# Transformer block with gated delta-rule, stick-breaking attention, short convolution and MLP

A Trainium2 kernel in Tile, and a series of changes to it. Each change is traced through the code, then its result is given.

The kernel keeps activations transposed, with features on partitions and 512 tokens along the free dimension, and splits float32 operands into a high and a low float32r part, so that `gemm` sums three matmuls per weight tile in one of three `mm` PSUM banks. `wload` brings weights in on `nc.sync` and splits them on Scalar and Vector in four-slot rings named `raw`, `whi` and `wlo`. Six gated delta-rule heads go through `gdn_in`, `gdn_base` (the inverse of a triangular matrix) and `gdn_scan` (four chunks of 128 tokens), interleaved with `sc_group` and `gdn_gate`; then six stick-breaking attention heads, the output projection, the MLP and the final norm follow. The pools `gdn` and `sbp` are opened one after the other inside `ph`, while `per` lasts for the whole kernel. Semaphores between engines are generated from the accesses to each tile, and a tile's slot is reused after its last access.

## The inputs

The reference program's inputs, by name, type and shape:

~~~text
x: float32 [1, 512, 2048]
norm1_w: float32 [1, 2048]
w_in: float32 [1, 2048, 6924]
sc_conv_w: float32 [1, 3, 512]
gdn_conv_w: float32 [1, 4, 2304]
gdn_a_log: float32 [1, 6]
gdn_dt_bias: float32 [1, 6]
gdn_norm_w: float32 [1, 128]
w_out: float32 [1, 2048, 2048]
norm2_w: float32 [1, 2048]
w_up: float32 [1, 2048, 8192]
w_down: float32 [1, 8192, 2048]
final_norm_w: float32 [2048]
~~~

## The kernel

This version passes the check below.

~~~python
import math
from contextlib import ExitStack
import numpy as np
import concourse.bacc as bacc
import concourse.bass as bass
import concourse.tile as tile
from concourse import mybir
from concourse.bass_utils import run_bass_kernel_spmd
from concourse.masks import make_identity
F32 = mybir.dt.float32
F32R = mybir.dt.float32r
AF = mybir.ActivationFunctionType
ALU = mybir.AluOpType
P = 128
T = 512
NB = T // P
D = 2048
KT = D // P
NH = 6
NG = 4
FF = 8192
EPS = 1e-6
NEG = -30000.0
SCALE = P ** -0.5
CHUNK_KT = 4
FBLK = 8
ORDER = [10, 11, 12, 6, 7, 8, 9, 0, 1, 2, 3, 13, 4, 14, 5, 15]
MMB = 3
WPRIO = 400
CPRIO = 2000
C_N1, C_N2, C_NF = 0, 16, 32
C_SCW = 48
C_GCW = C_SCW + 12
C_AL = C_GCW + 72
C_DT = C_AL + 6
C_NW = C_DT + 6
C_END = C_NW + 1
SB_COLS = {0: (0, 512), 1: (512, 384), 3: (896, 128), 2: (1024, 256)}
SB_TOT = 1280
def trunk(ctx, tc, xT, wv1, wv2, wa, wo, wu, wd, vec, out, dbg=None):
    nc = tc.nc
    V, S, G, PE = nc.vector, nc.scalar, nc.gpsimd, nc.tensor
    per = ctx.enter_context(tc.tile_pool(name="per", bufs=1))
    ps = ctx.enter_context(tc.tile_pool(name="ps", bufs=1, space=bass.MemoryType.PSUM))
    dr = ctx.enter_context(tc.tile_pool(name="dr", bufs=1, space=bass.MemoryType.DRAM))
    nc.scalar.preload_act_table_set("natural_log_exp_and_others")
    pool_of = {}
    def mmps():
        return ps.tile([P, 512], F32, name="mm", tag="mm", bufs=MMB)
    def xps(tag):
        pool, bufs = pool_of[tag]
        return pool.tile([P, 512], F32, name=tag, tag=tag, bufs=bufs)
    def psum_pool(name, **tags):
        cm = tc.tile_pool(name=name, bufs=1, space=bass.MemoryType.PSUM, reuse_waits="tile")
        pool = cm.__enter__()
        for t, n in tags.items():
            pool_of[t] = (pool, n)
        return cm
    def tmp(n=512):
        return per.tile([P, n], F32, name="tmp", tag="tmp", bufs=4)
    def big():
        return per.tile([P, 2, 512], F32R, name="big", tag="big", bufs=16)
    def f32t(shape, name):
        return per.tile(shape, F32, name=name)
    def wload(src, n):
        with tc.high_priority(WPRIO):
            raw = per.tile([P, 512], F32, name="raw", tag="raw", bufs=4)
            nc.sync.dma_start(out=raw[:, :n], in_=src)
            hi = per.tile([P, 512], F32R, name="whi", tag="whi", bufs=4)
            lo = per.tile([P, 512], F32R, name="wlo", tag="wlo", bufs=4)
            S.copy(out=hi[:, :n], in_=raw[:, :n])
            V.tensor_tensor(out=lo[:, :n], in0=raw[:, :n], in1=hi[:, :n].bitcast(F32), op=ALU.subtract)
        return hi, lo
    def mm3(p, lh, ll, rh, rl, first, last):
        PE.matmul(p, lhsT=lh, rhs=rh, start=first, stop=False)
        PE.matmul(p, lhsT=lh, rhs=rl, start=False, stop=False)
        PE.matmul(p, lhsT=ll, rhs=rh, start=False, stop=last)
    def gemm(src, acts, ts=slice(0, T)):
        p = mmps()[:, :ts.stop - ts.start]
        nk = len(acts)
        for c in range(0, nk, CHUNK_KT):
            hi, lo = wload(src[:, c:c + CHUNK_KT, :].rearrange("p k f -> p (k f)"), CHUNK_KT * P)
            for k in range(CHUNK_KT):
                s = slice(k * P, (k + 1) * P)
                a = acts[c + k]
                mm3(p, hi[:, s], lo[:, s], a[:, 0, ts], a[:, 1, ts], c + k == 0, c + k == nk - 1)
        return p
    def silu(x, s):
        S.activation(out=s, in_=x, func=AF.Abs)
        S.activation(out=s, in_=s, func=AF.Exp, scale=-1.0)
        S.activation(out=s, in_=s, func=AF.Ln, bias=1.0)
        V.scalar_tensor_tensor(out=s, in0=x, scalar=0.0, in1=s, op0=ALU.min, op1=ALU.subtract)
        S.activation(out=s, in_=s, func=AF.Exp)
        G.tensor_tensor(out=x, in0=x, in1=s, op=ALU.mult)
    def rsqrt_exp(o, i, scale, bias):
        S.activation(out=o, in_=i, func=AF.Ln, scale=scale, bias=eps_c)
        if bias is None:
            S.activation(out=o, in_=o, func=AF.Exp, scale=-0.5)
        else:
            S.activation(out=o, in_=o, func=AF.Exp, scale=-0.5, bias=bias)
    vc = f32t([P, C_END], "vc")
    nc.sync.dma_start(out=vc, in_=vec)
    eps_c = f32t([P, 1], "eps_c")
    V.memset(eps_c, EPS)
    lns_c = f32t([P, 1], "lns_c")
    V.memset(lns_c, math.log(SCALE))
    ones = f32t([P, P], "ones")
    V.memset(ones, 1.0)
    def col(c):
        return vc[:, c:c + 1]
    ph = tc.tile_pool(name="ph", bufs=1, reuse_waits="tile")
    ph_pool = ph.__enter__()
    def pt(shape, name, tag=None, bufs=1, dt=F32):
        return ph_pool.tile(shape, dt, name=name, tag=tag or name, bufs=bufs)
    ident = pt([P, P], "ident")
    make_identity(nc, ident)
    onesR = pt([P, P], "onesR", dt=F32R)
    S.copy(out=onesR, in_=ones)
    U32 = pt([P, P], "U32")
    G.affine_select(out=U32, in_=ones, compare_op=ALU.is_ge, fill=0.0, base=0,
                    pattern=[[1, P]], channel_multiplier=-1)
    SL32 = pt([P, P], "SL32")
    G.affine_select(out=SL32, in_=ones, compare_op=ALU.is_gt, fill=0.0, base=0,
                    pattern=[[-1, P]], channel_multiplier=1)
    SLR = pt([P, P], "SLR", dt=F32R)
    S.copy(out=SLR, in_=SL32)
    xw = []
    acc = per.tile([P, 512], F32, name="acc", tag="acc")
    pp0 = psum_pool("ps_v", v=4, r=1)
    v1p = [xps("v") for _ in range(NB)]
    for k in range(KT):
        xr = per.tile([P, 512], F32, name="xr", tag="xr", bufs=3)
        nc.sync.dma_start(out=xr, in_=xT[:, k, :])
        a = big()
        w = col(C_N1 + k)
        S.activation(out=a[:, 0], in_=xr, func=AF.Copy, scale=w)
        V.scalar_tensor_tensor(out=a[:, 1], in0=xr, scalar=w, in1=a[:, 0].bitcast(F32),
                               op0=ALU.mult, op1=ALU.subtract)
        hi, lo = wload(wv1[:, k, :], 268)
        for b in range(NB):
            s = slice(b * P, (b + 1) * P)
            mm3x = v1p[b][:, :268]
            PE.matmul(mm3x, lhsT=a[:, 0, s], rhs=hi[:, :268], start=k == 0, stop=False)
            PE.matmul(mm3x, lhsT=a[:, 0, s], rhs=lo[:, :268], start=False, stop=False)
            PE.matmul(mm3x, lhsT=a[:, 1, s], rhs=hi[:, :268], start=False, stop=k == KT - 1)
        if k == 0:
            S.activation(out=acc, in_=xr, func=AF.Square)
        else:
            sq = tmp()
            S.activation(out=sq, in_=xr, func=AF.Square)
            G.tensor_tensor(out=acc, in0=acc, in1=sq, op=ALU.add)
        xw.append(a)
    R = pt([P, 512], "R")
    p = xps("r")
    PE.matmul(p, lhsT=ones, rhs=acc, start=True, stop=True)
    rsqrt_exp(R, p, 1.0 / D, None)
    rtok = pt([P, NB], "rtok")
    p = xps("r")
    for b in range(NB):
        PE.matmul(p[:, b * P:(b + 1) * P], lhsT=acc[:, b * P:(b + 1) * P], rhs=ones, start=True, stop=True)
    rsqrt_exp(rtok, p.rearrange("p (b f) -> p b f", b=NB)[:, :, 0], 1.0 / D, None)
    rtoks = pt([P, NB], "rtoks")
    S.mul(out=rtoks, in_=rtok, mul=SCALE)
    def v_evac(src_of_blk, pool):
        hl = pool.tile([P, 2, NB, 256], F32R, name="vhl", bufs=2)
        v3 = pool.tile([P, 256], F32, name="v3", bufs=2)
        for b in range(NB):
            src = src_of_blk(b)
            S.activation(out=hl[:, 0, b], in_=src, func=AF.Copy, scale=rtok[:, b:b + 1])
            V.scalar_tensor_tensor(out=hl[:, 1, b], in0=src, scalar=rtok[:, b:b + 1],
                                   in1=hl[:, 0, b].bitcast(F32), op0=ALU.mult, op1=ALU.subtract)
            if b == NB - 1:
                S.activation(out=v3, in_=src, func=AF.Copy, scale=rtok[:, b:b + 1])
        return hl, v3
    vt = [None] * 3
    ab = pt([P, NB, 12], "ab")
    for b in range(NB):
        V.tensor_scalar(out=ab[:, b], in0=v1p[b][:, 256:268], scalar1=rtok[:, b:b + 1], scalar2=None, op0=ALU.mult)
    vd = dr.tile([P, NB, 256], F32, name="vd")
    for c in range(2):
        t = tmp()
        for b in (2 * c, 2 * c + 1):
            S.activation(out=t[:, (b % 2) * 256:(b % 2) * 256 + 256], in_=v1p[b][:, :256], func=AF.Copy,
                         scale=rtok[:, b:b + 1])
        nc.sync.dma_start(out=vd[:, 2 * c:2 * c + 2].rearrange("p b f -> p (b f)"), in_=t)
    def v_load():
        hl = sp_pool.tile([P, 2, NB, 256], F32R, name="vhl", bufs=2)
        v3 = sp_pool.tile([P, 256], F32, name="v3", bufs=2)
        for c in range(2):
            t = tmp()
            nc.sync.dma_start(out=t, in_=vd[:, 2 * c:2 * c + 2].rearrange("p b f -> p (b f)"))
            o = hl[:, :, 2 * c:2 * c + 2].rearrange("p w b f -> p w (b f)")
            S.copy(out=o[:, 0], in_=t)
            V.tensor_tensor(out=o[:, 1], in0=t, in1=o[:, 0].bitcast(F32), op=ALU.subtract)
            if c == 1:
                S.copy(out=v3, in_=t[:, 256:512])
        vt[0] = (hl, v3)
    def v_stage(i):
        pp = [mmps(), mmps()]
        for c in range(0, KT, 2):
            hi, lo = wload(wv2[i - 1][:, c:c + 2, :].rearrange("p k f -> p (k f)"), 512)
            for kk in range(2):
                k = c + kk
                ws = slice(kk * 256, kk * 256 + 256)
                for b in range(NB):
                    s = slice(b * P, (b + 1) * P)
                    o = pp[b // 2][:, (b % 2) * 256:(b % 2) * 256 + 256]
                    PE.matmul(o, lhsT=xw[k][:, 0, s], rhs=hi[:, ws], start=k == 0 and b % 2 == 0, stop=False)
                    PE.matmul(o, lhsT=xw[k][:, 0, s], rhs=lo[:, ws], start=False, stop=False)
                    PE.matmul(o, lhsT=xw[k][:, 1, s], rhs=hi[:, ws], start=False, stop=k == KT - 1 and b % 2 == 1)
        vt[i] = v_evac(lambda b: pp[b // 2][:, (b % 2) * 256:(b % 2) * 256 + 256], sp_pool)
    ys = [None] * KT
    def ytile(i):
        return per.tile([P, 512], F32, name="y", tag=f"y{i}", bufs=(10, 6)[i])
    g6 = pt([P, NB, NH], "g6")
    be = pt([P, NB, NH], "be")
    t1 = pt([P, NB, NH], "t1")
    t2 = pt([P, NB, NH], "t2")
    ea = pt([P, NH], "ea")
    bc = lambda ap: ap.unsqueeze(1).broadcast_to([P, NB, NH])
    V.tensor_tensor(out=t1, in0=ab[:, :, 0:NH], in1=bc(vc[:, C_DT:C_DT + NH]), op=ALU.add)
    S.activation(out=ea, in_=vc[:, C_AL:C_AL + NH], func=AF.Exp)
    V.scalar_tensor_tensor(out=t2, in0=t1, scalar=-1.0, in1=t1, op0=ALU.mult, op1=ALU.min)
    S.activation(out=t2, in_=t2, func=AF.Exp)
    S.activation(out=t2, in_=t2, func=AF.Ln, bias=1.0)
    V.scalar_tensor_tensor(out=t1, in0=t1, scalar=0.0, in1=t2, op0=ALU.max, op1=ALU.add)
    V.scalar_tensor_tensor(out=g6, in0=t1, scalar=-1.0, in1=bc(ea), op0=ALU.mult, op1=ALU.mult)
    bt = ab[:, :, NH:2 * NH]
    V.scalar_tensor_tensor(out=t2, in0=bt, scalar=-1.0, in1=bt, op0=ALU.mult, op1=ALU.min)
    S.activation(out=t2, in_=t2, func=AF.Exp)
    S.activation(out=t2, in_=t2, func=AF.Ln, bias=1.0)
    V.scalar_tensor_tensor(out=t1, in0=bt, scalar=0.0, in1=t2, op0=ALU.min, op1=ALU.subtract)
    S.activation(out=be, in_=t1, func=AF.Exp)
    ghl = pt([P, 2, NB, NH], "ghl", dt=F32R)
    S.copy(out=ghl[:, 0], in_=g6)
    V.tensor_tensor(out=ghl[:, 1], in0=g6, in1=ghl[:, 0].bitcast(F32), op=ALU.subtract)
    negeg = pt([P, NB, NH], "negeg")
    edec = pt([P, NB, NH], "edec")
    elast = pt([P, NB, NH], "elast")
    p = xps("r")
    g_flat = g6.rearrange("p b h -> p (b h)")
    n24 = NB * NH
    PE.matmul(p[:, 0:n24], lhsT=U32, rhs=g_flat, start=True, stop=True)
    PE.matmul(p[:, 32:32 + n24], lhsT=SL32, rhs=g_flat, start=True, stop=True)
    PE.matmul(p[:, 64:64 + n24], lhsT=ones, rhs=g_flat, start=True, stop=True)
    fl = lambda a: a.rearrange("p b h -> p (b h)")
    S.activation(out=fl(negeg), in_=p[:, 0:n24], func=AF.Exp)
    posg = pt([P, NB, NH], "posg")
    S.copy(out=posg, in_=negeg)
    V.tensor_scalar(out=negeg, in0=negeg, scalar1=-1.0, scalar2=None, op0=ALU.mult)
    S.activation(out=fl(edec), in_=p[:, 32:32 + n24], func=AF.Exp)
    S.activation(out=fl(elast), in_=p[:, 64:64 + n24], func=AF.Exp)
    pp0.__exit__(None, None, None)
    ppg = psum_pool("ps_g", i=8 - MMB - 3, b=1, s=1, o=1)
    gdn = tc.tile_pool(name="gdn", bufs=1, reuse_waits="tile")
    gp = gdn.__enter__()
    def gt(shape, name, tag=None, bufs=1, dt=F32):
        return gp.tile(shape, dt, name=name, tag=tag or name, bufs=bufs)
    q4 = lambda a: a.rearrange("p (b f) -> p b f", b=NB)
    def conv_silu(p, ti):
        xp = gt([P, 516], "xp", bufs=1)
        G.memset(xp[:, 0:3], 0.0)
        V.tensor_tensor(out=xp[:, 3:515], in0=p, in1=R, op=ALU.mult)
        cv = gt([P, 512], "cv", bufs=2)
        w = lambda i: col(C_GCW + ti * 4 + i)
        S.activation(out=cv, in_=xp[:, 3:515], func=AF.Copy, scale=w(3))
        for i in (2, 1, 0):
            V.scalar_tensor_tensor(out=cv, in0=xp[:, i:i + 512], scalar=w(i), in1=cv, op0=ALU.mult, op1=ALU.add)
        silu(cv, gt([P, 512], "sg", bufs=1))
        return cv
    def l2n(cv, bias):
        sq = gt([P, 512], "g", tag="g", bufs=4)
        G.tensor_tensor(out=sq, in0=cv, in1=cv, op=ALU.mult)
        hl = [gt([P, 512], "g", tag="g", bufs=4, dt=F32R) for _ in range(2)]
        S.copy(out=hl[0], in_=sq)
        G.tensor_tensor(out=hl[1], in0=sq, in1=hl[0].bitcast(F32), op=ALU.subtract)
        p = xps("i")
        for i in range(2):
            PE.matmul(p, lhsT=onesR, rhs=hl[i], start=i == 0, stop=i == 1)
        rsqrt_exp(sq, p, 1.0, bias)
        return q4(cv), q4(sq)
    heads, gb = {}, {}
    def gdn_in(h):
        st = {}
        c, r = l2n(conv_silu(gemm(wa[3 * h], xw), NH + h), None)
        kq = gt([P, NB, 2, P], "kq", bufs=3)
        V.tensor_tensor(out=kq[:, :, 0], in0=c, in1=r, op=ALU.mult)
        c, r = l2n(conv_silu(gemm(wa[3 * h + 1], xw), h), lns_c)
        V.tensor_tensor(out=kq[:, :, 1], in0=c, in1=r, op=ALU.mult)
        cv = conv_silu(gemm(wa[3 * h + 2], xw), 2 * NH + h)
        vtok = ytile(1)
        p = xps("i")
        for b in range(NB):
            PE.transpose(p[:, b * P:(b + 1) * P], cv[:, b * P:(b + 1) * P], ident)
        S.copy(out=vtok, in_=p)
        G1 = [gt([P, NB, P], "g", tag="g", bufs=4, dt=F32R) for i in range(2)]
        for i in range(2):
            G.tensor_tensor(out=G1[i], in0=U32.unsqueeze(1).broadcast_to([P, NB, P]),
                            in1=ghl[:, i, :, h:h + 1].bitcast(F32).broadcast_to([P, NB, P]), op=ALU.mult)
        p = xps("i")
        for i in range(2):
            PE.matmul(p, lhsT=SLR, rhs=G1[i].rearrange("p b f -> p (b f)"), start=i == 0, stop=i == 1)
        dti = gt([P, 512], "g", tag="g", bufs=4)
        dts = gt([P, 512], "g", tag="g", bufs=4)
        S.activation(out=dti, in_=p, func=AF.Exp)
        G.affine_select(out=q4(dts), in_=q4(dti), compare_op=ALU.is_gt, fill=0.0, base=0,
                        pattern=[[0, NB], [1, P]], channel_multiplier=-1)
        G.affine_select(out=q4(dti), in_=q4(dti), compare_op=ALU.is_ge, fill=0.0, base=0,
                        pattern=[[0, NB], [1, P]], channel_multiplier=-1)
        G.tensor_tensor(out=q4(dts), in0=q4(dts), in1=be[:, :, h:h + 1].broadcast_to([P, NB, P]), op=ALU.mult)
        AT, MT = ytile(1), gt([P, 512], "MT", bufs=3)
        for c in range(2):
            p = xps("i")
            pv = p.rearrange("p (b w f) -> p b w f", b=2, w=2)
            for b in range(2):
                PE.matmul(pv[:, b], lhsT=kq[:, 2 * c + b, 0], rhs=kq[:, 2 * c + b], start=True, stop=True)
            s = slice(2 * c, 2 * c + 2)
            V.tensor_tensor(out=q4(MT)[:, s], in0=pv[:, :, 0], in1=q4(dts)[:, s], op=ALU.mult)
            V.tensor_tensor(out=q4(AT)[:, s], in0=pv[:, :, 1], in1=q4(dti)[:, s], op=ALU.mult)
        st.update(kq=kq, vtok=vtok, AT=AT, MT=MT)
        heads[h] = st
    def gdn_kdec(h):
        kq = heads[h]["kq"]
        kdec = gt([P, 512], "kdec", bufs=2)
        p = xps("s")
        for b in range(NB):
            PE.transpose(p[:, b * P:(b + 1) * P], kq[:, b, 0], ident)
        V.tensor_tensor(out=q4(kdec), in0=q4(p), in1=edec[:, :, h:h + 1].broadcast_to([P, NB, P]), op=ALU.mult)
        heads[h]["kdec"] = kdec
    def gdn_base(h):
        MT = heads[h]["MT"]
        if not gb:
            gb.update(Bq=gt([P, 32, 32], "Bq"), Yq=gt([P, 32, 32], "Yq"), tq=gt([P, 256], "tq"),
                      XT0=gt([P, 512], "XT0"), MT1=gt([P, 512], "MT1"), MT2=gt([P, 512], "MT2"))
            for n in ("XT0", "MT1", "MT2"):
                G.memset(gb[n], 0.0)
        Bq, Yq, tq, XT0, MT1, MT2 = (gb[n] for n in ("Bq", "Yq", "tq", "XT0", "MT1", "MT2"))
        p0 = 32 * (h % 2)
        eng = V
        sm = dr.tile([P, NB, P], F32, name="sm", tag="sm", bufs=2)
        nc.sync.dma_start(out=sm, in_=q4(MT))
        for s in range(NB):
            nc.sync.dma_start(
                out=Bq[p0 + 4 * s:p0 + 4 * s + 4],
                in_=sm[32 * s:32 * s + 32, :, 32 * s:32 * s + 32].rearrange("a k b -> k a b"))
        B, Y, t = Bq[p0:p0 + 16], Yq[p0:p0 + 16], tq[p0:p0 + 16]
        Yf = Y.rearrange("p a b -> p (a b)")
        G.memset(Yf, 0.0)
        G.memset(Yf[:, 0:1024:33], 1.0)
        for i in range(31, 0, -1):
            n = 32 - i
            tv = t[:, :i * n].rearrange("p (a b) -> p a b", a=i)
            eng.tensor_tensor(out=tv, in0=B[:, 0:i, i:i + 1].broadcast_to([16, i, n]),
                              in1=Y[:, i:i + 1, i:32].broadcast_to([16, i, n]), op=ALU.mult)
            eng.tensor_tensor(out=Y[:, 0:i, i:32], in0=Y[:, 0:i, i:32], in1=tv, op=ALU.subtract)
        sy = dr.tile([16, 32, 32], F32, name="sy", tag="sy", bufs=2)
        nc.sync.dma_start(out=sy, in_=Y)
        for s in range(NB):
            nc.sync.dma_start(
                out=q4(XT0)[32 * s:32 * s + 32, :, 32 * s:32 * s + 32],
                in_=sy[4 * s:4 * s + 4].rearrange("k a b -> a k b"))
        xx = lambda: gt([P, 512], "xx", tag="xx", bufs=3)
        X0 = xx()
        V.transpose(out=X0, in_=XT0)
        for s in (0, 2):
            S.copy(out=q4(MT1)[32 * s:32 * s + 32, :, 32 * s + 32:32 * s + 64],
                   in_=q4(MT)[32 * s:32 * s + 32, :, 32 * s + 32:32 * s + 64])
        S.copy(out=q4(MT2)[0:64, :, 64:128], in_=q4(MT)[0:64, :, 64:128])
        def prod(lhs, rhs):
            p = xps("b")
            for b in range(NB):
                s = slice(b * P, (b + 1) * P)
                PE.matmul(p[:, s], lhsT=lhs[:, s], rhs=rhs[:, s], start=True, stop=True)
            return p
        A, XT1, X1 = xx(), xx(), xx()
        S.copy(out=A, in_=prod(MT1, X0))
        V.tensor_tensor(out=XT1, in0=XT0, in1=prod(A, XT0), op=ALU.subtract)
        p = xps("b")
        for b in range(NB):
            PE.transpose(p[:, b * P:(b + 1) * P], XT1[:, b * P:(b + 1) * P], ident)
        S.copy(out=X1, in_=p)
        A2 = xx()
        S.copy(out=A2, in_=prod(MT2, X1))
        V.tensor_tensor(out=MT, in0=XT1, in1=prod(A2, XT1), op=ALU.subtract)
    def gdn_scan(h):
        st = heads.pop(h)
        kq, vtok, AT, XT = (st[n] for n in ("kq", "vtok", "AT", "MT"))
        kdec = st["kdec"]
        Sp = Sn = None
        for c in range(NB):
            s = slice(c * P, (c + 1) * P)
            if c == 0:
                bp = vtok[:, s]
            else:
                p = xps("s")
                PE.matmul(p[:, :P], lhsT=kq[:, c, 0], rhs=Sp, start=True, stop=True)
                bp = gt([P, P], "bp", bufs=2)
                V.scalar_tensor_tensor(out=bp, in0=p[:, :P], scalar=negeg[:, c, h:h + 1], in1=vtok[:, s],
                                       op0=ALU.mult, op1=ALU.add)
            p = xps("s")
            PE.matmul(p[:, :P], lhsT=XT[:, s], rhs=bp, start=True, stop=True)
            vn = gt([P, P], "vn", bufs=2)
            S.activation(out=vn, in_=p[:, :P], func=AF.Copy, scale=be[:, c, h:h + 1])
            if c < NB - 1:
                p = xps("s")
                PE.matmul(p[:, :P], lhsT=kdec[:, s], rhs=vn, start=True, stop=True)
                Sn = gt([P, P], "Sn", bufs=2)
                if c == 0:
                    S.copy(out=Sn, in_=p[:, :P])
                else:
                    V.scalar_tensor_tensor(out=Sn, in0=Sp, scalar=elast[:, c, h:h + 1], in1=p[:, :P],
                                           op0=ALU.mult, op1=ALU.add)
            po = xps("o")
            PE.matmul(po[:, P:2 * P], lhsT=AT[:, s], rhs=vn, start=True, stop=True)
            if c == 0:
                S.copy(out=vtok[:, s], in_=po[:, P:2 * P])
            else:
                PE.matmul(po[:, :P], lhsT=kq[:, c, 1], rhs=Sp, start=True, stop=True)
                oi = gt([P, P], "oi", bufs=1)
                S.copy(out=oi, in_=po[:, P:2 * P])
                V.scalar_tensor_tensor(out=vtok[:, s], in0=po[:, :P], scalar=posg[:, c, h:h + 1], in1=oi,
                                       op0=ALU.mult, op1=ALU.add)
            Sp = Sn
        sq = XT
        S.activation(out=sq, in_=vtok, func=AF.Square)
        ss = gt([P, NB], "ss", bufs=2)
        V.tensor_reduce(out=ss, in_=q4(sq), axis=mybir.AxisListType.X, op=ALU.add)
        rsqrt_exp(ss, ss, 1.0 / P, None)
        V.tensor_tensor(out=q4(sq), in0=q4(vtok), in1=ss.unsqueeze(2).broadcast_to([P, NB, P]), op=ALU.mult)
        po = xps("o")
        for b in range(NB):
            PE.transpose(po[:, b * P:(b + 1) * P], sq[:, b * P:(b + 1) * P], ident)
        y = ytile(0)
        S.activation(out=y, in_=po, func=AF.Copy, scale=col(C_NW))
        ys[10 + h] = y
    def gdn_gate(h):
        p = gemm(wa[18 + h], xw)
        z = tmp()
        V.tensor_tensor(out=z, in0=p, in1=R, op=ALU.mult)
        silu(z, tmp())
        y = ys[10 + h]
        G.tensor_tensor(out=y, in0=y, in1=z, op=ALU.mult)
    R2 = None
    def sc_group(g):
        pc = gemm(wa[36 + 3 * g], xw)
        c = tmp()
        V.tensor_tensor(out=c, in0=pc, in1=R, op=ALU.mult)
        G.tensor_tensor(out=c, in0=c, in1=R, op=ALU.mult)
        phh = gemm(wa[36 + 3 * g + 1], xw)
        u = tmp(516)
        G.memset(u[:, 0:2], 0.0)
        V.tensor_tensor(out=u[:, 2:514], in0=phh, in1=c, op=ALU.mult)
        w = lambda i: col(C_SCW + g * 3 + i)
        y = ytile(0)
        S.activation(out=y, in_=u[:, 2:514], func=AF.Copy, scale=w(2))
        for i in (1, 0):
            V.scalar_tensor_tensor(out=y, in0=u[:, i:i + 512], scalar=w(i), in1=y, op0=ALU.mult, op1=ALU.add)
        G.tensor_tensor(out=y, in0=y, in1=R, op=ALU.mult)
        pb = gemm(wa[36 + 3 * g + 2], xw)
        V.tensor_tensor(out=y, in0=pb, in1=y, op=ALU.mult)
        ys[6 + g] = y
    def sb_split(p, name):
        hl = sp_pool.tile([P, 2, 512], F32R, name=name, tag=name, bufs=2)
        S.copy(out=hl[:, 0], in_=p)
        V.tensor_tensor(out=hl[:, 1], in0=p, in1=hl[:, 0].bitcast(F32), op=ALU.subtract)
        l3 = sp_pool.tile([P, P], F32, name=name + "3", tag=name + "3", bufs=2)
        S.copy(out=l3, in_=p[:, 384:512])
        return hl, l3
    qk = {}
    def sb_qk(h):
        qk[h] = sb_split(gemm(wa[24 + 2 * h], xw), "sq") + sb_split(gemm(wa[24 + 2 * h + 1], xw), "sk")
    def sb_attn(h):
        qh, q3, kh, k3 = qk.pop(h)
        vhl, v3 = vt[h // 2]
        hs = slice((h % 2) * P, (h % 2) * P + P)
        zs = sp_pool.tile([P, SB_TOT], F32, name="zs")
        e = sp_pool.tile([P, SB_TOT], F32, name="e")
        pz13 = xps("z")
        banks = {0: xps("z"), 1: pz13, 3: pz13, 2: xps("z")}
        off = {0: 0, 1: 0, 3: 384, 2: 0}
        for kb in (0, 1, 3, 2):
            st, n = SB_COLS[kb]
            o = banks[kb][:, off[kb]:off[kb] + n]
            ks = slice(kb * P, (kb + 1) * P)
            if kb < 3:
                mm3(o, kh[:, 0, ks], kh[:, 1, ks], qh[:, 0, kb * P:], qh[:, 1, kb * P:], True, True)
            else:
                PE.matmul(o, lhsT=k3, rhs=q3, start=True, stop=True)
            V.scalar_tensor_tensor(out=zs[:, st:st + n], in0=o, scalar=rtoks[:, kb:kb + 1], in1=R[:, kb * P:],
                                   op0=ALU.mult, op1=ALU.mult)
            G.affine_select(out=zs[:, st:st + P], in_=zs[:, st:st + P], compare_op=ALU.is_gt, fill=NEG,
                            base=0, pattern=[[1, P]], channel_multiplier=-1)
        V.scalar_tensor_tensor(out=e, in0=zs, scalar=-1.0, in1=zs, op0=ALU.mult, op1=ALU.min)
        S.activation(out=e, in_=e, func=AF.Exp)
        S.activation(out=e, in_=e, func=AF.Ln, bias=1.0)
        lf = sp_pool.tile([P, SB_TOT], F32, name="lf")
        V.scalar_tensor_tensor(out=lf, in0=zs, scalar=0.0, in1=e, op0=ALU.max, op1=ALU.add)
        V.scalar_tensor_tensor(out=zs, in0=zs, scalar=0.0, in1=e, op0=ALU.min, op1=ALU.subtract)
        hl = sp_pool.tile([P, 2, SB_TOT], F32R, name="hl", tag="hl", bufs=1)
        S.copy(out=hl[:, 0], in_=lf)
        V.tensor_tensor(out=hl[:, 1], in0=lf, in1=hl[:, 0].bitcast(F32), op=ALU.subtract)
        pr13 = xps("z")
        rb = {0: xps("z"), 1: pr13, 3: pr13, 2: xps("z")}
        for kb in (0, 1, 3, 2):
            st, n = SB_COLS[kb]
            for k2 in range(kb, NB):
                s2, n2 = SB_COLS[k2]
                o = rb[kb][:, off[kb] + n - n2:off[kb] + n]
                first, last = k2 == kb, k2 == NB - 1
                if k2 < 3:
                    for i in range(2):
                        PE.matmul(o, lhsT=SLR if first else onesR, rhs=hl[:, i, s2:s2 + n2],
                                  start=first and i == 0, stop=False)
                else:
                    PE.matmul(o, lhsT=SL32 if first else ones, rhs=lf[:, s2:s2 + n2], start=first, stop=last)
        for st, n, b in ((0, 512, rb[0]), (512, 512, pr13), (1024, 256, rb[2])):
            V.tensor_tensor(out=zs[:, st:st + n], in0=zs[:, st:st + n], in1=b[:, :n], op=ALU.subtract)
        S.activation(out=zs, in_=zs, func=AF.Exp)
        hl = sp_pool.tile([P, 2, SB_TOT], F32R, name="hl", tag="hl", bufs=1)
        S.copy(out=hl[:, 0], in_=zs)
        V.tensor_tensor(out=hl[:, 1], in0=zs, in1=hl[:, 0].bitcast(F32), op=ALU.subtract)
        po = xps("o")
        for kb in range(NB):
            st, n = SB_COLS[kb]
            o = po[:, kb * P:]
            if kb < 3:
                PE.matmul(o, lhsT=vhl[:, 0, kb, hs], rhs=hl[:, 0, st:st + n], start=kb == 0, stop=False)
                PE.matmul(o, lhsT=vhl[:, 0, kb, hs], rhs=hl[:, 1, st:st + n], start=False, stop=False)
                PE.matmul(o, lhsT=vhl[:, 1, kb, hs], rhs=hl[:, 0, st:st + n], start=False, stop=False)
            else:
                PE.matmul(o, lhsT=v3[:, hs], rhs=zs[:, st:st + n], start=False, stop=True)
        y = ytile(1)
        S.copy(out=y, in_=po)
        ys[h] = y
    def base(h):
        with tc.high_priority(CPRIO):
            gdn_base(h)
    def scan(h):
        with tc.high_priority(CPRIO):
            gdn_kdec(h)
            gdn_scan(h)
    gdn_in(0)
    base(0)
    gdn_in(1)
    scan(0)
    base(1)
    gdn_in(2)
    scan(1)
    base(2)
    sc_group(0)
    gdn_in(3)
    scan(2)
    base(3)
    gdn_gate(0)
    gdn_gate(1)
    gdn_in(4)
    scan(3)
    base(4)
    gdn_gate(2)
    sc_group(1)
    gdn_in(5)
    scan(4)
    base(5)
    gdn_gate(3)
    sc_group(2)
    sc_group(3)
    gdn_gate(4)
    scan(5)
    gdn.__exit__(None, None, None)
    ppg.__exit__(None, None, None)
    pps = psum_pool("ps_s", z=8 - MMB - 1, o=1)
    sbp = tc.tile_pool(name="sbp", bufs=1, reuse_waits="tile")
    sp_pool = sbp.__enter__()
    sb_qk(0)
    v_load()
    sb_attn(0)
    sb_qk(1)
    sb_attn(1)
    v_stage(1)
    sb_qk(2)
    sb_attn(2)
    sb_qk(3)
    sb_attn(3)
    sb_qk(4)
    v_stage(2)
    sb_attn(4)
    sb_qk(5)
    sb_attn(5)
    gdn_gate(5)
    sbp.__exit__(None, None, None)
    pps.__exit__(None, None, None)
    if dbg is not None:
        for k in range(KT):
            nc.sync.dma_start(out=dbg[:, k, :], in_=ys[k])
    ph.__exit__(None, None, None)
    late = ctx.enter_context(tc.tile_pool(name="late", bufs=1, reuse_waits="tile"))
    ctx.push(psum_pool("ps_l", r=1))
    yh = []
    for k in ORDER:
        a = big()
        S.copy(out=a[:, 0], in_=ys[k])
        V.tensor_tensor(out=a[:, 1], in0=ys[k], in1=a[:, 0].bitcast(F32), op=ALU.subtract)
        yh.append(a)
    x1, xw2 = [], []
    acc2 = per.tile([P, 512], F32, name="acc2", tag="acc")
    for m in range(KT):
        xr = per.tile([P, 512], F32, name="xr", tag="xr", bufs=3)
        nc.sync.dma_start(out=xr, in_=xT[:, m, :])
        p = gemm(wo[m], yh)
        x = ytile(0 if m < 10 else 1)
        V.tensor_tensor(out=x, in0=p, in1=xr, op=ALU.add)
        a = late.tile([P, 2, 512], F32R, name="xw2", tag="xw2", bufs=16)
        w = col(C_N2 + m)
        S.activation(out=a[:, 0], in_=x, func=AF.Copy, scale=w)
        V.scalar_tensor_tensor(out=a[:, 1], in0=x, scalar=w, in1=a[:, 0].bitcast(F32),
                               op0=ALU.mult, op1=ALU.subtract)
        if m == 0:
            S.activation(out=acc2, in_=x, func=AF.Square)
        else:
            sq = tmp()
            S.activation(out=sq, in_=x, func=AF.Square)
            G.tensor_tensor(out=acc2, in0=acc2, in1=sq, op=ALU.add)
        x1.append(x)
        xw2.append(a)
    Rb = per.tile([P, 512], F32, name="Rb")
    p = xps("r")
    PE.matmul(p, lhsT=ones, rhs=acc2, start=True, stop=True)
    rsqrt_exp(Rb, p, 1.0 / D, None)
    nblk = FF // P // FBLK
    for fb in range(nblk):
        hs = []
        for f in range(FBLK):
            p = gemm(wu[fb * FBLK + f], xw2)
            t = tmp()
            V.scalar_tensor_tensor(out=t, in0=p, scalar=0.0, in1=Rb, op0=ALU.max, op1=ALU.mult)
            S.activation(out=t, in_=t, func=AF.Square)
            a = big()
            S.copy(out=a[:, 0], in_=t)
            V.tensor_tensor(out=a[:, 1], in0=t, in1=a[:, 0].bitcast(F32), op=ALU.subtract)
            hs.append(a)
        if fb < nblk - 1:
            for m in range(KT):
                p = gemm(wd[fb, m], hs)
                V.tensor_tensor(out=x1[m], in0=p, in1=x1[m], op=ALU.add)
    HT = T // 2
    for th in range(2):
        t = slice(th * HT, th * HT + HT)
        pr = xps("r")[:, :HT]
        for m in range(KT):
            x = x1[m][:, t]
            p = gemm(wd[nblk - 1, m], hs, t)
            V.tensor_tensor(out=x, in0=p, in1=x, op=ALU.add)
            if m == 0:
                S.activation(out=acc2[:, t], in_=x, func=AF.Square)
            else:
                sq = tmp()[:, :HT]
                S.activation(out=sq, in_=x, func=AF.Square)
                if m < KT - 1:
                    G.tensor_tensor(out=acc2[:, t], in0=acc2[:, t], in1=sq, op=ALU.add)
            S.activation(out=x, in_=x, func=AF.Copy, scale=col(C_NF + m))
        PE.matmul(pr, lhsT=ones, rhs=acc2[:, t], start=True, stop=False)
        PE.matmul(pr, lhsT=ones, rhs=sq, start=False, stop=True)
        rsqrt_exp(Rb[:, t], pr, 1.0 / D, None)
        for m in range(KT):
            e = G if m % 3 == 2 else V
            x = x1[m][:, t]
            e.tensor_tensor(out=x, in0=x, in1=Rb[:, t], op=ALU.mult)
            nc.sync.dma_start(out=out[:, m, t], in_=x)
def _ktile(w):
    K, N = w.shape
    return w.reshape(K // P, P, N).transpose(1, 0, 2)
def layout(x, norm1_w, w_in, sc_conv_w, gdn_conv_w, gdn_a_log, gdn_dt_bias, gdn_norm_w,
           w_out, norm2_w, w_up, w_down, final_norm_w):
    win = w_in[0]
    kc = lambda a: np.ascontiguousarray(a)
    cols = []
    for h in range(NH):
        cols += [3840 + 768 + h * P, 3840 + h * P, 3840 + 1536 + h * P]
    cols += [6144 + h * P for h in range(NH)]
    for h in range(NH):
        cols += [h * P, 768 + h * P]
    for g in range(NG):
        cols += [2816 + g * P, 3328 + g * P, 2304 + g * P]
    wt = _ktile(win)
    wa = kc(np.stack([wt[:, :, c:c + P] for c in cols]))
    wv1 = kc(np.concatenate([wt[:, :, 1536:1792], wt[:, :, 6912:6924]], axis=2))
    wv2 = kc(np.stack([wt[:, :, 1792:2048], wt[:, :, 2048:2304]]))
    wo = _ktile(w_out[0]).reshape(P, KT, KT, P)[:, ORDER]
    wo = kc(wo.transpose(2, 0, 1, 3))
    wu = kc(_ktile(w_up[0]).reshape(P, KT, FF // P, P).transpose(2, 0, 1, 3))
    wd = _ktile(w_down[0]).reshape(P, FF // P // FBLK, FBLK, KT, P)
    wd = kc(wd.transpose(1, 3, 0, 2, 4))
    pcol = lambda v: v.reshape(-1, P).T
    rep = lambda v: np.broadcast_to(v[None, :], (P, v.shape[0]))
    scw = sc_conv_w[0].reshape(3, NG, P).transpose(2, 1, 0).reshape(P, 12)
    gcw = gdn_conv_w[0].reshape(4, 18, P).transpose(2, 1, 0).reshape(P, 72)
    vec = kc(np.concatenate([
        pcol(norm1_w[0]), pcol(norm2_w[0]), pcol(final_norm_w), scw, gcw,
        rep(gdn_a_log[0]), rep(gdn_dt_bias[0]), gdn_norm_w[0].reshape(P, 1)], axis=1))
    xT = kc(_ktile(x[0].T))
    return dict(xT=xT, wv1=wv1, wv2=wv2, wa=wa, wo=wo, wu=wu, wd=wd, vec=vec)
def kernel(**inputs):
    arrays = layout(**{k: np.asarray(v) for k, v in inputs.items()})
    nc = bacc.Bacc("TRN2", target_bir_lowering=False, num_devices=1)
    args = {k: nc.dram_tensor(f"in_{k}_dram", a.shape, mybir.dt.from_np(a.dtype), kind="ExternalInput").ap()
            for k, a in arrays.items()}
    args["out"] = nc.dram_tensor("out_0_dram", (P, KT, T), F32, kind="ExternalOutput").ap()
    with tile.TileContext(nc, schedule_with_timeline_sim=True) as tc:
        with ExitStack() as ctx:
            trunk(ctx, tc, **args)
    r = run_bass_kernel_spmd(nc, [{f"in_{k}_dram": a for k, a in arrays.items()}], core_ids=[0])
    o = np.asarray(r.results[0]["out_0_dram"])
    return np.ascontiguousarray(o.transpose(1, 0, 2).reshape(D, T).T)[None]
~~~

## The check

Each version is built for the chip and then run in the instruction-level simulator with its race detector on. The run must end, and the outputs must be finite and agree with the reference within bounds. A version can fail by a data race (a PSUM bank conflict among them), a semaphore race, a deadlock, NaN or inf, wrong values, a read of memory that it has not written, or a refusal by the build. The simulator fills memory that was never written with NaN and refuses most reads of bytes that still belong to an earlier tile. Tile gives a tile its slot at its first write; tiles of one tag take their slots in the order in which the code first writes them, while other ready work may be reordered; a deadlock over slots is found when the kernel is built.

## Change 1, to the kernel above

~~~diff
--- before.py
+++ after.py
@@ -386,7 +386,8 @@
         st = heads.pop(h)
         kq, vtok, AT, XT = (st[n] for n in ("kq", "vtok", "AT", "MT"))
         kdec = st["kdec"]
-        Sp = Sn = None
+        po = xps("o")
+        Sp = None
         for c in range(NB):
             s = slice(c * P, (c + 1) * P)
             if c == 0:
@@ -410,34 +411,23 @@
                 else:
                     V.scalar_tensor_tensor(out=Sn, in0=Sp, scalar=elast[:, c, h:h + 1], in1=p[:, :P],
                                            op0=ALU.mult, op1=ALU.add)
-            po = xps("o")
-            PE.matmul(po[:, P:2 * P], lhsT=AT[:, s], rhs=vn, start=True, stop=True)
-            if c == 0:
-                S.copy(out=vtok[:, s], in_=po[:, P:2 * P])
-            else:
-                PE.matmul(po[:, :P], lhsT=kq[:, c, 1], rhs=Sp, start=True, stop=True)
-                oi = gt([P, P], "oi", bufs=1)
-                S.copy(out=oi, in_=po[:, P:2 * P])
-                V.scalar_tensor_tensor(out=vtok[:, s], in0=po[:, :P], scalar=posg[:, c, h:h + 1], in1=oi,
-                                       op0=ALU.mult, op1=ALU.add)
+            if c > 0:
+                PE.matmul(po[:, s], lhsT=Sp, rhs=kq[:, c, 1], start=True, stop=False)
+            PE.matmul(po[:, s], lhsT=vn, rhs=AT[:, s], start=c == 0, stop=True)
             Sp = Sn
-        sq = XT
-        S.activation(out=sq, in_=vtok, func=AF.Square)
-        ss = gt([P, NB], "ss", bufs=2)
-        V.tensor_reduce(out=ss, in_=q4(sq), axis=mybir.AxisListType.X, op=ALU.add)
-        rsqrt_exp(ss, ss, 1.0 / P, None)
-        V.tensor_tensor(out=q4(sq), in0=q4(vtok), in1=ss.unsqueeze(2).broadcast_to([P, NB, P]), op=ALU.mult)
-        po = xps("o")
-        for b in range(NB):
-            PE.transpose(po[:, b * P:(b + 1) * P], sq[:, b * P:(b + 1) * P], ident)
+        sq = tmp()
+        S.activation(out=sq, in_=po, func=AF.Square)
+        pr = xps("s")
+        PE.matmul(pr, lhsT=ones, rhs=sq, start=True, stop=True)
+        rsqrt_exp(sq, pr, 1.0 / P, None)
         y = ytile(0)
-        S.activation(out=y, in_=po, func=AF.Copy, scale=col(C_NW))
+        V.scalar_tensor_tensor(out=y, in0=po, scalar=col(C_NW), in1=sq, op0=ALU.mult, op1=ALU.mult)
         ys[10 + h] = y
     def gdn_gate(h):
         p = gemm(wa[18 + h], xw)
         z = tmp()
         V.tensor_tensor(out=z, in0=p, in1=R, op=ALU.mult)
-        silu(z, tmp())
+        S.activation(out=z, in_=z, func=AF.Silu)
         y = ys[10 + h]
         G.tensor_tensor(out=y, in0=y, in1=z, op=ALU.mult)
     R2 = None
~~~

The change accumulates each head's scan output transposed in one `po` bank across all chunks, normalises it with a `ones` matmul, and uses `AF.Silu` in `gdn_gate`. Two things are to be checked: whether the `Sp` term enters `po` with the per-token factor `posg` that the output needs, and whether each `start=True` in the shared `po` bank leaves the columns of earlier chunks intact.

In the kernel, the line with `scalar=posg[:, c, h:h + 1], in1=oi,` multiplies the state product by `posg`, the exponential of the running sum of `g6` inside a chunk, one value per token. The new line `PE.matmul(po[:, s], lhsT=Sp, rhs=kq[:, c, 1], start=True, stop=False)` forms the transposed product. Its operands are the state at the chunk's start and the normalised query, and neither contains `posg`. Since `g6` is negative, `posg` lies below 1, so for chunks 1 to 3, tokens 128 to 511, the state term enters too large beside the `AT` term. The later normalisation scales a token's whole sum and cannot restore a factor missing from one summand.

The Trainium skill's page "PSUM — Partial Sum Buffer" says that the first matmul of a group clears the bank's written-bits and not its data. Columns of earlier chunks are finished when a later `start=True` comes, and no matmul adds to them again, so they stay intact. In chunks 1 to 3 the `vn` matmul adds onto columns just written, and in chunk 0 it starts its own. The second place holds, and `y` leaves `gdn_scan` with wrong values.

Verdict: it gives wrong values.

Result: the version gave wrong values.

~~~text
output 0 (1, 512, 2048): relative error 6.717e-01 (under 2e-2 is asked for); farthest at (0, 506, 1966): 26.160499572753906 for -13.096941947937012
~~~

## Change 2, to the kernel above

~~~diff
--- before.py
+++ after.py
@@ -26,7 +26,7 @@
 FBLK = 8
 ORDER = [10, 11, 12, 6, 7, 8, 9, 0, 1, 2, 3, 13, 4, 14, 5, 15]
 MMB = 3
-WPRIO = 400
+WPRIO = 150
 CPRIO = 2000
 C_N1, C_N2, C_NF = 0, 16, 32
 C_SCW = 48
@@ -85,13 +85,6 @@
                 a = acts[c + k]
                 mm3(p, hi[:, s], lo[:, s], a[:, 0, ts], a[:, 1, ts], c + k == 0, c + k == nk - 1)
         return p
-    def silu(x, s):
-        S.activation(out=s, in_=x, func=AF.Abs)
-        S.activation(out=s, in_=s, func=AF.Exp, scale=-1.0)
-        S.activation(out=s, in_=s, func=AF.Ln, bias=1.0)
-        V.scalar_tensor_tensor(out=s, in0=x, scalar=0.0, in1=s, op0=ALU.min, op1=ALU.subtract)
-        S.activation(out=s, in_=s, func=AF.Exp)
-        G.tensor_tensor(out=x, in0=x, in1=s, op=ALU.mult)
     def rsqrt_exp(o, i, scale, bias):
         S.activation(out=o, in_=i, func=AF.Ln, scale=scale, bias=eps_c)
         if bias is None:
@@ -256,6 +249,14 @@
     gp = gdn.__enter__()
     def gt(shape, name, tag=None, bufs=1, dt=F32):
         return gp.tile(shape, dt, name=name, tag=tag or name, bufs=bufs)
+    Bq = gt([P, 32, 32], "Bq")
+    Yq = gt([P, 32, 32], "Yq")
+    tq = gt([P, 256], "tq")
+    XT0 = gt([P, 512], "XT0")
+    MT1 = gt([P, 512], "MT1")
+    MT2 = gt([P, 512], "MT2")
+    for z in (XT0, MT1, MT2):
+        G.memset(z, 0.0)
     q4 = lambda a: a.rearrange("p (b f) -> p b f", b=NB)
     def conv_silu(p, ti):
         xp = gt([P, 516], "xp", bufs=1)
@@ -266,9 +267,9 @@
         S.activation(out=cv, in_=xp[:, 3:515], func=AF.Copy, scale=w(3))
         for i in (2, 1, 0):
             V.scalar_tensor_tensor(out=cv, in0=xp[:, i:i + 512], scalar=w(i), in1=cv, op0=ALU.mult, op1=ALU.add)
-        silu(cv, gt([P, 512], "sg", bufs=1))
+        S.activation(out=cv, in_=cv, func=AF.Silu)
         return cv
-    def l2n(cv, bias):
+    def l2n(cv, o, bias):
         sq = gt([P, 512], "g", tag="g", bufs=4)
         G.tensor_tensor(out=sq, in0=cv, in1=cv, op=ALU.mult)
         hl = [gt([P, 512], "g", tag="g", bufs=4, dt=F32R) for _ in range(2)]
@@ -278,15 +279,13 @@
         for i in range(2):
             PE.matmul(p, lhsT=onesR, rhs=hl[i], start=i == 0, stop=i == 1)
         rsqrt_exp(sq, p, 1.0, bias)
-        return q4(cv), q4(sq)
-    heads, gb = {}, {}
+        V.tensor_tensor(out=o, in0=q4(cv), in1=q4(sq), op=ALU.mult)
+    heads = {}
     def gdn_in(h):
         st = {}
-        c, r = l2n(conv_silu(gemm(wa[3 * h], xw), NH + h), None)
         kq = gt([P, NB, 2, P], "kq", bufs=3)
-        V.tensor_tensor(out=kq[:, :, 0], in0=c, in1=r, op=ALU.mult)
-        c, r = l2n(conv_silu(gemm(wa[3 * h + 1], xw), h), lns_c)
-        V.tensor_tensor(out=kq[:, :, 1], in0=c, in1=r, op=ALU.mult)
+        l2n(conv_silu(gemm(wa[3 * h], xw), NH + h), kq[:, :, 0], None)
+        l2n(conv_silu(gemm(wa[3 * h + 1], xw), h), kq[:, :, 1], lns_c)
         cv = conv_silu(gemm(wa[3 * h + 2], xw), 2 * NH + h)
         vtok = ytile(1)
         p = xps("i")
@@ -329,12 +328,6 @@
         heads[h]["kdec"] = kdec
     def gdn_base(h):
         MT = heads[h]["MT"]
-        if not gb:
-            gb.update(Bq=gt([P, 32, 32], "Bq"), Yq=gt([P, 32, 32], "Yq"), tq=gt([P, 256], "tq"),
-                      XT0=gt([P, 512], "XT0"), MT1=gt([P, 512], "MT1"), MT2=gt([P, 512], "MT2"))
-            for n in ("XT0", "MT1", "MT2"):
-                G.memset(gb[n], 0.0)
-        Bq, Yq, tq, XT0, MT1, MT2 = (gb[n] for n in ("Bq", "Yq", "tq", "XT0", "MT1", "MT2"))
         p0 = 32 * (h % 2)
         eng = V
         sm = dr.tile([P, NB, P], F32, name="sm", tag="sm", bufs=2)
@@ -345,8 +338,8 @@
                 in_=sm[32 * s:32 * s + 32, :, 32 * s:32 * s + 32].rearrange("a k b -> k a b"))
         B, Y, t = Bq[p0:p0 + 16], Yq[p0:p0 + 16], tq[p0:p0 + 16]
         Yf = Y.rearrange("p a b -> p (a b)")
-        G.memset(Yf, 0.0)
-        G.memset(Yf[:, 0:1024:33], 1.0)
+        eng.memset(Yf, 0.0)
+        eng.memset(Yf[:, 0:1024:33], 1.0)
         for i in range(31, 0, -1):
             n = 32 - i
             tv = t[:, :i * n].rearrange("p (a b) -> p a b", a=i)
@@ -359,7 +352,7 @@
             nc.sync.dma_start(
                 out=q4(XT0)[32 * s:32 * s + 32, :, 32 * s:32 * s + 32],
                 in_=sy[4 * s:4 * s + 4].rearrange("k a b -> a k b"))
-        xx = lambda: gt([P, 512], "xx", tag="xx", bufs=3)
+        xx = lambda: gt([P, 512], "xx", tag="xx", bufs=4)
         X0 = xx()
         V.transpose(out=X0, in_=XT0)
         for s in (0, 2):
@@ -437,7 +430,7 @@
         p = gemm(wa[18 + h], xw)
         z = tmp()
         V.tensor_tensor(out=z, in0=p, in1=R, op=ALU.mult)
-        silu(z, tmp())
+        S.activation(out=z, in_=z, func=AF.Silu)
         y = ys[10 + h]
         G.tensor_tensor(out=y, in0=y, in1=z, op=ALU.mult)
     R2 = None
@@ -540,31 +533,29 @@
             gdn_kdec(h)
             gdn_scan(h)
     gdn_in(0)
+    sc_group(0)
     base(0)
     gdn_in(1)
     scan(0)
+    sc_group(1)
     base(1)
     gdn_in(2)
     scan(1)
+    gdn_gate(0)
     base(2)
-    sc_group(0)
     gdn_in(3)
     scan(2)
+    gdn_gate(1)
     base(3)
-    gdn_gate(0)
-    gdn_gate(1)
     gdn_in(4)
     scan(3)
+    gdn_gate(2)
     base(4)
-    gdn_gate(2)
-    sc_group(1)
     gdn_in(5)
     scan(4)
+    sc_group(2)
     base(5)
-    gdn_gate(3)
-    sc_group(2)
     sc_group(3)
-    gdn_gate(4)
     scan(5)
     gdn.__exit__(None, None, None)
     ppg.__exit__(None, None, None)
@@ -586,6 +577,8 @@
     sb_attn(4)
     sb_qk(5)
     sb_attn(5)
+    gdn_gate(3)
+    gdn_gate(4)
     gdn_gate(5)
     sbp.__exit__(None, None, None)
     pps.__exit__(None, None, None)
~~~

The change lowers `WPRIO`, uses `AF.Silu`, hoists the `gdn_base` buffers, lets `l2n` write `kq`, moves two memsets to Vector, gives `xx` four slots and reorders calls. Two things are to be checked: whether the new call order lets every tile of `y0`, `y1`, `kq` and `MT` obtain its slot, and whether `AF.Silu` matches the removed `silu` within the bounds.

`ytile(0)` is called by four `sc_group` and six `gdn_scan` calls, ten first writes for ten `y0` slots; `x1[0]` to `x1[9]` come after all sixteen `ys` are read into `yh`. `gdn_in(h)` stands after `scan(h - 2)` and before `scan(h - 1)`, so two heads are live: two of three `kq` and `MT` slots, and four `vtok` and `AT` tiles in six `y1` slots. The six `sb_attn` outputs follow `scan(5)`. Every slot wait points backwards in the code. Each `gdn_gate(h)` follows `scan(h)` and precedes `ph.__exit__(None, None, None)`, so `R` is still there.

The removed `silu` forms min(x, 0) − ln(1 + exp(−|x|)), which is the log of the sigmoid, takes `Exp` and multiplies by x. That is x·sigmoid(x), the function `AF.Silu` names. The Trainium skill's page "ScalarE: Activation LUTs" lists Silu and says that a table load is placed before each activation that needs one, so only table rounding differs. In `gdn`, the dropped `sg` frees 2,048 bytes, exactly the fourth `xx` slot.

Verdict: it passes the check.

Result: the version passed the check.

## Change 3, on top of change 2

~~~diff
--- before.py
+++ after.py
@@ -352,7 +352,7 @@
             nc.sync.dma_start(
                 out=q4(XT0)[32 * s:32 * s + 32, :, 32 * s:32 * s + 32],
                 in_=sy[4 * s:4 * s + 4].rearrange("k a b -> a k b"))
-        xx = lambda: gt([P, 512], "xx", tag="xx", bufs=4)
+        xx = lambda: gt([P, 512], "xx", tag="xx", bufs=3)
         X0 = xx()
         V.transpose(out=X0, in_=XT0)
         for s in (0, 2):
@@ -541,21 +541,25 @@
     base(1)
     gdn_in(2)
     scan(1)
-    gdn_gate(0)
     base(2)
+    sc_group(0)
     gdn_in(3)
     scan(2)
+    base(3)
+    gdn_gate(0)
     gdn_gate(1)
-    base(3)
     gdn_in(4)
     scan(3)
+    base(4)
     gdn_gate(2)
-    base(4)
+    sc_group(1)
     gdn_in(5)
     scan(4)
+    base(5)
+    gdn_gate(3)
     sc_group(2)
-    base(5)
     sc_group(3)
+    gdn_gate(4)
     scan(5)
     gdn.__exit__(None, None, None)
     ppg.__exit__(None, None, None)
@@ -577,8 +581,6 @@
     sb_attn(4)
     sb_qk(5)
     sb_attn(5)
-    gdn_gate(3)
-    gdn_gate(4)
     gdn_gate(5)
     sbp.__exit__(None, None, None)
     pps.__exit__(None, None, None)
~~~

The change returns `xx` to three slots, moves several `gdn_gate` and `sc_group` calls, and adds later calls of `sc_group(0)` and `sc_group(1)` beside the earlier ones. Two things are to be checked: whether all first writes under tag `y0` find one of its ten slots while `ys` names complete tiles, and whether the five `xx` tiles of `gdn_base` pass through three slots without a circular wait.

Before `x1`, `y0` is in code order first written by `sc_group(0)`, `scan(0)`, `sc_group(1)`, `scan(1)`, `sc_group(0)`, `scan(2)`, `scan(3)`, `sc_group(1)`, `scan(4)`, `sc_group(2)`, `sc_group(3)` and `scan(5)`: twelve tiles for ten slots. The repeats rebind `ys[6]` and `ys[7]`, so the first two `sc_group` tiles are last accessed by `V.tensor_tensor(out=y, in0=pb, in1=y, op=ALU.mult)` in their own calls. Those two slots return, and ten live tiles remain. The repeats compute from the same `xw`, `R` and weights, so `ys` names complete tiles. `gdn_gate(3)` and `gdn_gate(4)` both stand after `scan(4)`.

`gdn_base` first writes `X0`, `A`, `XT1`, `X1` and `A2`. `X1` can take the slot of `X0`, whose last readers are the matmuls of `prod(MT1, X0)`; their result is already copied into `A`. `A2` can take the slot of `A`, last read by `prod(A, XT0)`, whose bank the subtraction into `XT1` has emptied. The next head's `X0` can take the slot of `X1`, last read by `prod(MT2, X1)`. Each wait ends at an earlier line, so no circle forms.

Verdict: it passes the check.

Result: the version passed the check.

## Change 4, on top of change 2

~~~diff
--- before.py
+++ after.py
@@ -26,7 +26,7 @@
 FBLK = 8
 ORDER = [10, 11, 12, 6, 7, 8, 9, 0, 1, 2, 3, 13, 4, 14, 5, 15]
 MMB = 3
-WPRIO = 150
+WPRIO = 400
 CPRIO = 2000
 C_N1, C_N2, C_NF = 0, 16, 32
 C_SCW = 48
~~~

The change raises `WPRIO` from 150 to 400, so the scheduler favours the weight loads and splits in `wload` more strongly. Two things are to be checked: whether the slots of `raw`, `whi` and `wlo` taken earlier are always released, those of `whi` and `wlo` by matmuls that can obtain a bank, and whether loads queued earlier on `nc.sync` never wait on work that needs the later `sm` or `sy` transfers.

`raw`, `whi` and `wlo` have four slots each and are first written in code order, so the chunk that stands first in the code gets its slots before any later chunk. `raw` returns after the `S.copy` and the subtraction of its own `wload`; `whi` and `wlo` return after the chunk's matmuls. In `gemm` and `v_stage` those write `mm` banks, `MMB = 3` in number and also taken in code order; in the opening loop they write the four `v` banks, which the four tiles of `v1p` fill exactly. `gemm` uses one bank and `v_stage` two, and the lines that empty them, such as `V.tensor_tensor(out=xp[:, 3:515], in0=p, in1=R, op=ALU.mult)`, stand before the next `gemm`. Every one of these slot and bank waits runs backwards in the code, whatever the priority.

A weight load reads a kernel input and, apart from its turn on `nc.sync` and the earlier DMA on its completion semaphore, waits only for a `raw` slot, which comes from the free slots at its first write. The split that freed this slot already stands earlier in the schedule, so the load cannot wait on an `sm` or `sy` transfer placed behind it. Which of a ready transfer and a ready load is chosen first changes the time and not the result.

Verdict: it passes the check.

Result: the version passed the check.

## Change 5, to the kernel above

~~~diff
--- before.py
+++ after.py
@@ -359,7 +359,7 @@
             nc.sync.dma_start(
                 out=q4(XT0)[32 * s:32 * s + 32, :, 32 * s:32 * s + 32],
                 in_=sy[4 * s:4 * s + 4].rearrange("k a b -> a k b"))
-        xx = lambda: gt([P, 512], "xx", tag="xx", bufs=3)
+        xx = lambda: gt([P, 512], "xx", tag="xx", bufs=4)
         X0 = xx()
         V.transpose(out=X0, in_=XT0)
         for s in (0, 2):
~~~

The change raises the slot count of tag `xx` in `gdn_base` from three to four. Two things are to be checked: whether the pools `per`, `ph` and `gdn` together still fit in the usable SBUF of a partition, and whether the fifth tile, `A2`, takes a slot only after the last read of the tile that held it.

`per`, `ph` and `gdn` are open together, since `gdn.__exit__(None, None, None)` comes before `ph.__exit__(None, None, None)` and `per` lasts to the end. A partition of `per` holds 65,536 bytes of `big`, 24,576 of `raw`, `whi` and `wlo`, 32,768 of `y0` and `y1`, 8,320 of `tmp`, 6,144 of `xr` and 5,280 of the rest: 142,624. `ph` adds 5,856. The Trainium skill's page "SBUF — State Buffer" gives about 208 KiB usable, 212,992 bytes, so at most 64,512 remain.

In `gdn`, `kq` takes 12,288; `g`, `cv` with `kdec`, and `Bq` with `Yq` take 8,192 each; `MT`, and `XT0` with `MT1` and `MT2`, take 6,144 each; `xp`, `sg`, `tq` and the small scan tiles take 8,800. That is 57,952, and four `xx` slots of 2,048 make 66,144, which is at least 1,632 bytes too many.

The fifth tile, `A2`, can reuse the slot of `X0`, last read by `prod(MT1, X0)` before `A` is copied, so that place holds. The pool `gdn` cannot be placed, and the build refuses the kernel.

Verdict: the build refuses it.

Result: the version was refused by the build.

~~~text
ValueError: Not enough space for pool "gdn" with 64.59375 kb per partition, max_allocated=0 in MemoryType.SB. There was 62.84375 kb per partition left
  Pool allocated at kernel.py:256
  line 709, in kernel: with ExitStack() as ctx:
~~~
